# A change to a kernel

A Trainium2 kernel in Tile. Each change is traced through the code before it is run; then its result is given, and at the end why.

## The inputs

From the reference program:

~~~python
D_MODEL = 1024
BATCH = 1
SEQ = 1024
DEPTH = 2
CHUNK = 64
Q_BLOCK = 128
NORM_EPS = 1e-6
MLA_HEADS = 4
MLA_Q_RANK = 256
MLA_KV_RANK = 128
MLA_NOPE = 128
MLA_ROPE = 64
MLA_V = 128
MLA_WIDTH = MLA_HEADS * MLA_V
ROPE_THETA = 10000.0
SSD_HEADS = 8
SSD_HEAD_DIM = 64
SSD_WIDTH = SSD_HEADS * SSD_HEAD_DIM
SSD_GROUPS = 2
SSD_STATE = 128
SSD_CONV = 4
SSD_XBC = SSD_WIDTH + 2 * SSD_GROUPS * SSD_STATE
RWKV_HEADS = 8
RWKV_HEAD_DIM = 64
RWKV_WIDTH = RWKV_HEADS * RWKV_HEAD_DIM
DECAY_LORA = 64
ICLR_LORA = 64
DECAY_SCALE = 0.606531
GN_EPS = 64e-5
D_MIX = MLA_WIDTH + SSD_WIDTH + RWKV_WIDTH
IN_SPLIT_SIZES = (MLA_Q_RANK, MLA_KV_RANK, MLA_ROPE, MLA_WIDTH,
                  SSD_WIDTH, SSD_XBC, SSD_HEADS,
                  RWKV_WIDTH, RWKV_WIDTH, RWKV_WIDTH, DECAY_LORA, ICLR_LORA, RWKV_WIDTH)
D_IN = (MLA_Q_RANK + MLA_KV_RANK + MLA_ROPE + MLA_WIDTH + SSD_WIDTH + SSD_XBC + SSD_HEADS
        + 3 * RWKV_WIDTH + DECAY_LORA + ICLR_LORA + RWKV_WIDTH)
~~~

The reference program's inputs, by name, type and shape:

~~~text
x: float32 [1, 1024, 1024]
c: float32 [1, 1024]
positions: int32 [1, 1024]
ada_w: float32 [2, 1024, 3072]
ada_b: float32 [2, 3072]
norm_w: float32 [2, 1024]
w_in: float32 [2, 1024, 4680]
q_norm_w: float32 [2, 256]
w_uq: float32 [2, 256, 768]
kv_norm_w: float32 [2, 128]
w_ukv: float32 [2, 128, 1024]
conv_w: float32 [2, 4, 1024]
conv_b: float32 [2, 1024]
dt_bias: float32 [2, 8]
a_log: float32 [2, 8]
d_skip: float32 [2, 8]
ssd_norm_w: float32 [2, 512]
mu_rkv: float32 [2, 3, 512]
mu_w: float32 [2, 64]
mu_a: float32 [2, 64]
w0: float32 [2, 512]
w_lora_b: float32 [2, 64, 512]
a0: float32 [2, 512]
a_lora_b: float32 [2, 64, 512]
k_k: float32 [2, 512]
k_a: float32 [2, 512]
r_k: float32 [2, 8, 64]
lnx_w: float32 [2, 512]
lnx_b: float32 [2, 512]
w_out: float32 [2, 1536, 1024]
final_norm_w: float32 [1024]
~~~

## The kernel

This version passes the check below. Parts that the changes do not touch are left out, as marked.

~~~python
from contextlib import ExitStack
import concourse.bass as bass
import concourse.tile as tile
from concourse import bass_utils, mybir
from concourse._compat import with_exitstack
F32 = mybir.dt.float32
F32R = mybir.dt.float32r
I32 = mybir.dt.int32
AF = mybir.ActivationFunctionType
ALU = mybir.AluOpType
AX = mybir.AxisListType
L = 2
P = 128
KT = 8
HT = 512
NEG = -3.0e38
EPS = 1e-6
GN_EPS = 64e-5
DECAY = 0.606531
T_WA = 0
T_R, T_K, T_V, T_G = 1, 5, 9, 13
# ... lines 22 to 26 left out
T_GM = 33
N_TILES = 37
PP_NORM, PP_MUR, PP_MUK, PP_MUV, PP_MUWA = 0, 8, 12, 16, 20
# ... lines 30 to 32 left out
PP_QN, PP_KVN, PP_ADAB = 93, 95, 96
PP_DTB, PP_ALOG, PP_DSK, PP_FN = 120, 128, 136, 144
# ... lines 35 to 41 stand in the diff
    taps = taps or {}
    V, S, G, PE, SP = nc.vector, nc.scalar, nc.gpsimd, nc.tensor, nc.sync
    mark = taps.get("_mark", lambda x: None)
    if "_wrap" in taps:
        V, S, G, PE, SP = (taps["_wrap"](x) for x in (V, S, G, PE, SP))
    cpool = ctx.enter_context(tc.tile_pool(name="cpool", bufs=1))
    lpool = ctx.enter_context(tc.tile_pool(name="lpool", bufs=1))
    sm = ctx.enter_context(tc.tile_pool(name="sm", bufs=3))
    wp = ctx.enter_context(tc.tile_pool(name="wp", bufs=2))
    hp = ctx.enter_context(tc.tile_pool(name="hp", bufs=N_H2))
# ... lines 52 to 57 stand in the diff
    ctr = [0]
    def nm(s):
        ctr[0] += 1
        return f"{s}{ctr[0]}"
    def mk(pool, tag, dshape):
        def f(shape=dshape, dt=F32):
            return pool.tile(list(shape), dt, name=nm(tag), tag=tag)
        return f
    h2 = mk(hp, "h2", (P, HT))
# ... lines 67 to 79 stand in the diff
        return ap.bitcast(F32)
    def bc(ap, axis, n):
        u = ap.unsqueeze(axis)
# ... lines 83 to 85 left out
    def hs_(e):
        return slice(64 * e, 64 * e + 64)
# ... lines 88 to 94 left out
    ones = cst[:, C_ON:C_ON + 128]
# ... lines 96 to 103 left out
    S.activation(cth, craw, AF.Tanh, scale=0.5)
    V.scalar_tensor_tensor(cth, cth, 1.0, craw, op0=ALU.add, op1=ALU.mult)
    V.tensor_scalar(cact, cth, 0.5, None, op0=ALU.mult)
    rope_d = dr.tile([2, P, 1024], F32, name="rope_d", bufs=1)
    def make_rope():
# ... lines 109 to 114 left out
        kk = ru()
        V.tensor_scalar(kk, pos, 0.15915494309189535, 12582912.0, op0=ALU.mult, op1=ALU.add)
# ... lines 117 to 121 left out
        V.tensor_scalar(cc, pos, 1.5707963267948966, None, op0=ALU.add)
        V.tensor_scalar(kk, cc, 3.141592653589793, None, op0=ALU.is_gt)
        V.scalar_tensor_tensor(cc, kk, -6.283185307179586, cc, op0=ALU.mult, op1=ALU.add)
        for t in (pos, cc):
            V.tensor_scalar(t, t, pi, -pi, op0=ALU.min, op1=ALU.max)
            S.activation(t, t, AF.Sin)
# ... lines 128 to 146 stand in the diff
    def rows_bcast(r, pb, dg):
        V.tensor_tensor(dg.rearrange("p (j t) -> p j t", j=4), bc(ident, 1, 4), bc(r, 2, 128), op=ALU.mult)
        mm(pb, ones, dg)
    def sumsq(xs, alloc):
        acc = alloc()
        S.activation(acc, xs[0], AF.Square)
        for kt in range(1, KT):
            t = alloc()
            S.activation(t, xs[kt], AF.Square)
            (V if kt % 2 else G).tensor_tensor(acc, acc, t, op=ALU.add)
        return acc
    def layer_params(l):
        mark("params")
        pp = lpool.tile([P, NPP], F32, name=nm("pp"), tag="pp", bufs=2)
        SP.dma_start(pp, A["pp"][l])
        dp = lpool.tile([P, 96], F32, name=nm("dp"), tag="dp", bufs=2)
# ... lines 163 to 181 left out
        lora = lpool.tile([P, HT], F32, name=nm("lora"), tag="lora")
# ... lines 183 to 188 left out
        d["kc"] = dr.tile([4, 4, P, HT], F32, name=nm("kc"), tag="kc")
        d["kpc"] = dr.tile([2, P, HT], F32, name=nm("kpc"), tag="kpc")
        return d
    def ada(l, d):
        mark("ada")
        pp = d["pp"]
        md = lpool.tile([P, 24], F32, name=nm("md"), tag="md", bufs=2)
        for m in (1, 0, 2):
            acc = ru()
            for kt in range(KT):
                raw = wp.tile([P, 1024], F32, name=nm("wr"), tag="wr")
                SP.dma_start(raw, A["ada"][l, m, kt])
                if kt == 0:
# ... lines 202 to 208 stand in the diff
            V.tensor_tensor(o, pst[:, 0:8], pp[:, PP_ADAB + 8 * m:PP_ADAB + 8 * m + 8], op=ALU.add)
            if m == 1:
                V.scalar_tensor_tensor(o, o, 1.0, pp[:, PP_NORM:PP_NORM + 8], op0=ALU.add, op1=ALU.mult)
        d["B"], d["A"], d["gate"] = md[:, 0:8], md[:, 8:16], md[:, 16:24]
    def load_x(x_d, sl):
        xs = []
        for kt in range(KT):
            t = rt()
            SP.dma_start(t, x_d[:, kt, sl])
            xs.append(t)
# ... lines 219 to 229 stand in the diff
            t = xs[kt]
            V.tensor_tensor(t, t, pb, op=ALU.mult)
            V.tensor_scalar(t, t, d["A"][:, kt:kt + 1], d["B"][:, kt:kt + 1], op0=ALU.mult, op1=ALU.add)
# ... lines 233 to 237 left out
    def proj(pst, wh, wl, xh, xl, nk, w0=0, step=128):
        n = 3 * nk
        i = 0
        for kt in range(nk):
            ws = slice(w0 + kt * step, w0 + kt * step + 128)
# ... lines 243 to 252 stand in the diff
    def silu2(pst, dst, alloc):
        th = alloc()
        S.activation(th, pst, AF.Tanh, scale=0.5)
        V.scalar_tensor_tensor(dst, th, 1.0, pst, op0=ALU.add, op1=ALU.mult)
    def shifted(pst, d, muc, omc, hf, alloc):
        o = alloc()
        mu = d["pp"][:, muc:muc + 1]
        bnd = d["bnd"][:, omc:omc + 1]
        S.activation(o, pst, AF.Identity, scale=d["om"][:, omc:omc + 1])
        V.scalar_tensor_tensor(o[:, 1:HT], pst[:, 0:HT - 1], mu, o[:, 1:HT], op0=ALU.mult, op1=ALU.add)
        if hf == 0:
            V.tensor_scalar(bnd, pst[:, HT - 1:HT], mu, None, op0=ALU.mult)
        else:
# ... lines 266 to 289 stand in the diff
        G.tensor_scalar(lw, lw, -0.5 * DECAY, -0.5 * DECAY, op0=ALU.mult, op1=ALU.add)
        V.tensor_tensor_scan(lw, smask, lw, 0.0, op0=ALU.mult, op1=ALU.add)
        Pt = rt((P, 8, 65))
# ... lines 293 to 295 left out
        S.activation(iP, lw, AF.Exp, scale=-1.0)
        sq = lw
        S.activation(sq, k, AF.Square, scale=pp[:, PP_KK + p:PP_KK + p + 1])
# ... lines 299 to 301 left out
        V.tensor_tensor(m, m, k, op=ALU.mult)
        V.tensor_tensor(th, th, k, op=ALU.mult)
        bv = rk_()
        V.scalar_tensor_tensor(bv, r, pp[:, PP_RK + p:PP_RK + p + 1], m, op0=ALU.mult, op1=ALU.mult)
        BK = ru((P, 8, 2, 64))
        Ge = [ru((P, 8, 2, 64)) for _ in range(2)]
        for e in range(2):
            hs = hs_(e)
            V.tensor_tensor(BK[hs, :, e, :], c8(th)[hs], c8(iP)[hs], op=ALU.mult)
            G.tensor_tensor(BK[hs, :, 1 - e, :], c8(m)[hs], c8(iP)[hs], op=ALU.mult)
            V.scalar_tensor_tensor(Ge[e][hs, :, 0, :], c8(k)[hs], d["nkk"][hs, p:p + 1], Pt[hs, :, 0:64],
                                   op0=ALU.mult, op1=ALU.mult)
# ... lines 314 to 320 stand in the diff
        qd = dr.tile([4, 8, 32], F32, name=nm("qd"), tag="qd")
        for e in range(2):
# ... lines 323 to 329 stand in the diff
        Bm = rk_((P, 8, 64))
        for e in range(2):
# ... lines 332 to 338 stand in the diff
                       Ge[e][hs, 4 * g + c].rearrange("p a t -> p (a t)"))
                S.activation(Ar[hs, cs], pDv[hs, :, 0:64], AF.Copy)
                V.tensor_tensor(Bm[hs, cs], pDv[hs, :, 64:128], bc(minc[hs], 1, 4), op=ALU.mult)
                V.tensor_tensor(Ge[e][ks, cs].rearrange("p c a t -> p c (a t)"), pDv[ks],
# ... lines 343 to 355 stand in the diff
        for e in range(2):
# ... lines 357 to 368 stand in the diff
    def tinv(Ar, qd):
        mark("tinv")
        ad = dr.tile([4, 8, 32, 32], F32, name=nm("ad"), tag="ad")
# ... lines 372 to 384 left out
        iqs = s1(8, "iqs")
        iqm = s1(32, "iqm")
        V.tensor_tensor(iqm.rearrange("p (m s) -> p m s", s=4), iq.rearrange("p (m s) -> p m s", s=4),
# ... lines 388 to 402 stand in the diff
            SP.dma_start(td[:, :, s], TT[32 * s:32 * s + 32])
        T = rk_((P, 8, 64))
        G.memset(T, 0.0)
        tdv = td.rearrange("(a c) m s t -> a (m s) c t", c=8)
# ... lines 407 to 416 stand in the diff
        qb = [slice(64 * e + 32, 64 * e + 64) for e in range(2)]
# ... lines 418 to 422 left out
        for c in range(8):
            for e in range(2):
                mm(w2[qa[e], c], Ws[qb[e], c], T[qb[e], c, 32:64])
        for e in range(2):
            S.activation(T[qa[e], :, 32:64], w2[qa[e]], AF.Copy)
# ... lines 428 to 434 stand in the diff
            if hf == 0:
                V.memset(X[hs, 0, hs], 0.0)
            else:
                V.tensor_copy(X[hs, 0, hs], St[hs, p])
        Y = rk_((P, 8, 64))
# ... lines 440 to 448 stand in the diff
            Z = s1(64, "Z")
            S.activation(Z, pc[:, 0:64], AF.Copy)
# ... lines 451 to 461 stand in the diff
                if dst is not None:
                    V.scalar_tensor_tensor(dst, pc[hs, 128:192], PC[hs, c:c + 1], sp_[hs], op0=ALU.mult, op1=ALU.add)
# ... lines 464 to 470 stand in the diff
        mark("rtail")
        pp = d["pp"]
        mu = s1(8, "mu")
# ... lines 474 to 487 stand in the diff
        pTv = pT.rearrange("p (c t) -> p c t", c=4)
# ... lines 489 to 492 left out
        V.scalar_tensor_tensor(YT, YT, pp[:, PP_LNW + p:PP_LNW + p + 1], u["bv"], op0=ALU.mult, op1=ALU.add)
        V.scalar_tensor_tensor(YT, YT, pp[:, PP_LNB + p:PP_LNB + p + 1], u["sg"], op0=ALU.add, op1=ALU.mult)
        SP.dma_start(yd[2, p], YT)
    def ssd_dt(d, dtT):
# ... lines 497 to 503 stand in the diff
        xx, u, z, z2, q, dt, dA, ac = (sp[:, i] for i in range(8))
# ... lines 505 to 508 left out
        S.activation(u, u, AF.Exp, scale=-1.0)
        V.tensor_scalar(z, u, 2.0, None, op0=ALU.add)
        V.reciprocal(z, z)
        V.tensor_tensor(z, z, u, op=ALU.mult)
        V.tensor_tensor(z2, z, z, op=ALU.mult)
# ... lines 514 to 516 left out
        V.scalar_tensor_tensor(q, q, 1.0, z, op0=ALU.add, op1=ALU.mult)
# ... lines 518 to 524 stand in the diff
        ae = s1(2, "ae")
        V.tensor_copy(ae[0:32], aT[0:32, 63:128:64])
        accd = dr.tile([32, 128], F32, name=nm("accd"), tag="accd")
# ... lines 528 to 534 stand in the diff
        cd = sm.tile([P, 4, 8, 2], F32, name=nm("cd"), tag="cd", bufs=1)
# ... lines 536 to 538 left out
        y.update(dt=v4(dt), ac=v4(ac), e=v4(u), cd=cd, accd=accd)
        return y
    def conv(pst, d, fi, hf):
# ... lines 542 to 548 left out
        acc = b2()
        cw = [d["cvh"][:, 8 + 4 * fi + j:9 + 4 * fi + j] for j in range(4)]
        S.activation(acc, pst, AF.Identity, scale=cw[3], bias=d["cvh"][:, fi:fi + 1])
# ... lines 552 to 558 left out
    def ssd(l, d, H, hf, yd, kpe):
        pp = d["pp"]
        pst = inproj(l, T_KD, H)
        dtT = b2()
# ... lines 563 to 568 stand in the diff
        for g in range(2):
# ... lines 570 to 575 stand in the diff
            src = s["accd"].rearrange("(j h) t -> j h t", j=4)
            for par in range(2):
# ... lines 578 to 586 left out
                S.activation(ABs[i], ABs[i], AF.Exp)
# ... lines 588 to 594 stand in the diff
                h2s = slice(4 * g + 2 * i, 4 * g + 2 * i + 2)
                for q in range(2):
                    js = slice(2 * q, 2 * q + 2)
                    V.tensor_tensor(xdt[q][:, :, 2 * i:2 * i + 2], pv[:, js], bc(s["dt"][:, js, h2s], 3, 64), op=ALU.mult)
# ... lines 599 to 610 stand in the diff
                    cs = slice(128 * j + 64 * par, 128 * j + 64 * par + 64)
                    mm(pcv[hs_(par), j], u["B"][:, cs], u["C"][:, cs])
# ... lines 613 to 618 left out
            for j2 in range(2):
# ... lines 620 to 641 stand in the diff
                    for h in range(4):
                        for par in range(2):
                            rows = hs_(par)
# ... lines 645 to 652 left out
                else:
# ... lines 654 to 670 stand in the diff
            for g in range(2):
                V.scalar_tensor_tensor(t[:, 256 * g:256 * g + 256], pT[:, 256 * g:256 * g + 256], 0.5,
# ... lines 673 to 676 left out
        V.tensor_scalar(ss, ss, 1.0 / 512, EPS, op0=ALU.mult, op1=ALU.add)
        G.tensor_tensor(ss, ss, nhalf[:, 0:4], op=ALU.pow)
# ... lines 679 to 685 stand in the diff
            V.tensor_tensor(o.rearrange("p (f t) -> p f t", f=4), pT.rearrange("p (f t) -> p f t", f=4),
# ... lines 687 to 709 stand in the diff
                sq = t
            else:
                G.tensor_tensor(t, t, sq, op=ALU.add)
                r = rms_fin(t, 1.0 / 256, EPS)
                V.tensor_scalar(m["sq"], r, 192.0 ** -0.5, None, op0=ALU.mult)
        kvh, kvl = b2(dt=F32R), b2(dt=F32R)
        pst = inproj(l, T_KV, H)
        t, t2 = b2(), b2()
# ... lines 718 to 733 stand in the diff
            S.activation(sw[64 * b:64 * b + 32], src[64 * b + 32:64 * b + 64], AF.Copy)
            S.activation(sw[64 * b + 32:64 * b + 64], src[64 * b:64 * b + 32], AF.Copy)
# ... lines 736 to 809 stand in the diff
                Ps = [[], []]
                for a in range(2):
                    qb = 2 * qp + a
                    qs = slice(128 * qb, 128 * qb + 128)
                    n = 128 * (qb + 4 * hf + 1)
                    nb = (n + HT - 1) // HT
                    mx = s1(2, "mx")
# ... lines 817 to 830 stand in the diff
                        banks.append((pst, w))
                    sc = m["sq"][:, qb:qb + 1]
# ... lines 833 to 843 left out
                    rs = s1(1, "rsm")
# ... lines 845 to 853 stand in the diff
                            if last and kk == 1 and a == 0:
# ... lines 855 to 859 left out
                    ph, pl = b2(dt=F32R), b2(dt=F32R)
# ... lines 861 to 865 left out
                    for kk in range(2):
                        a0 = 128 if (last and kk == 1) else 0
# ... lines 868 to 908 stand in the diff
            xs = load_x(x_in, sl)
            if l > 0 and hf == 0:
                ada(l, d)
            H = make_h(d, xs, norm_stat(xs))
# ... lines 913 to 946 stand in the diff
    import numpy as np
# ... lines 948 to 973 left out
    rope = uq[..., 128:].reshape(2, 2, 128, 2, 128).transpose(0, 2, 3, 1, 4)
# ... lines 975 to 980 left out
    pp = [t(i["norm_w"])] + [t(i["mu_rkv"][:, j]) for j in range(3)]
# ... lines 982 to 1022 left out
~~~

## The check

Each version is built for the chip and then run in the instruction-level simulator with its race detector on. The run must end, and the outputs must be finite and agree with the reference within bounds. A version can fail by a data race, a semaphore race, a deadlock, NaN or inf, wrong values, a read of memory that it has not written, or a refusal by the build. The simulator fills memory that was never written with NaN and refuses most reads of bytes that still belong to an earlier tile. Tile gives a tile its slot at its first write; tiles of one tag take their slots in the order in which the code first writes them, while other ready work may be reordered; a deadlock over slots is found when the kernel is built.

## Change 1, to the kernel above

~~~diff
--- before.py
+++ after.py
@@ -35,7 +35,9 @@
 NPP = 152
 C_ID, C_MD, C_SM, C_BO, C_ON, C_IF, C_SG, C_W0, C_S4 = 0, 128, 256, 768, 896, 1024, 1025, 1026, 1282
 NCST = 1286
-N_H2, N_RU, N_RK, N_RT, N_B2 = 16, 11, 11, 12, 21
+N_H2, N_RU, N_RK, N_RT, N_RQ, N_B2 = 16, 8, 8, 9, 3, 29
+PSB = dict(ra=2, ch=1, mf=2, tf=1, sc=2)
+BUD = (50, 65, 65, 55)
 @with_exitstack
 def hybrid_layers_kernel(ctx: ExitStack, tc: tile.TileContext, A, out, taps=None):
     nc = tc.nc
@@ -52,6 +54,7 @@
     rup = ctx.enter_context(tc.tile_pool(name="rup", bufs=N_RU))
     rkp = ctx.enter_context(tc.tile_pool(name="rkp", bufs=N_RK))
     rtp = ctx.enter_context(tc.tile_pool(name="rtp", bufs=N_RT))
+    rqp = ctx.enter_context(tc.tile_pool(name="rqp", bufs=N_RQ))
     bp = ctx.enter_context(tc.tile_pool(name="bp", bufs=N_B2))
     dr = ctx.enter_context(tc.tile_pool(name="dr", bufs=2, space=bass.MemoryType.DRAM))
     ps = ctx.enter_context(tc.tile_pool(name="ps", bufs=2, space=bass.MemoryType.PSUM))
@@ -67,13 +70,14 @@
     ru = mk(rup, "ru", (P, 1024))
     rk_ = mk(rkp, "rk", (P, HT))
     rt = mk(rtp, "rt", (P, HT))
+    rq = mk(rqp, "rq", (P, HT))
     b2 = mk(bp, "b2", (P, HT))
     def s1(n, tag=None, bufs=None):
         if bufs:
             return sm.tile([P, n], F32, name=nm("s"), tag=tag or f"s{n}", bufs=bufs)
         return sm.tile([P, n], F32, name=nm("s"), tag=tag or f"s{n}")
     def bank(tag):
-        return ps.tile([P, HT], F32, name=nm("ps"), tag=tag)
+        return ps.tile([P, HT], F32, name=nm("ps"), tag=tag, bufs=PSB.get(tag, 2))
     def mm(o, lhsT, rhs, start=True, stop=True):
         PE.matmul(o, lhsT, rhs, start=start, stop=stop)
     def f32(ap):
@@ -128,19 +132,19 @@
         V.tensor_scalar(pos, pos, cst[:, C_SG:C_SG + 1], None, op0=ALU.mult)
         SP.dma_start(rope_d[0], cc)
         SP.dma_start(rope_d[1], pos)
+    def wt(tag, dt=F32):
+        return wp.tile([P, 1024], dt, name=nm(tag), tag=tag)
     def split_w(src):
-        raw = wp.tile([P, 1024], F32, name=nm("wr"), tag="wr")
+        raw, hi, lo = wt("wr"), wt("wh", F32R), wt("wl", F32R)
         SP.dma_start(raw, src)
-        lo = wp.tile([P, 1024], F32R, name=nm("wl"), tag="wl")
-        hi = wp.tile([P, 1024], F32R, name=nm("wh"), tag="wh")
         S.activation(hi, raw, AF.Copy)
         G.tensor_tensor(lo, raw, f32(hi), op=ALU.subtract)
         return hi, lo
-    def rms_fin(acc, mean_scale, eps):
-        pst = bank("tr")
+    def rms_fin(acc, mean_scale, eps, tag="tf"):
+        pst = bank(tag)
         for j in range(4):
             mm(pst[:, j:j + 1], acc[:, 128 * j:128 * j + 128], ones[:, 0:1])
-        r = s1(4)
+        r = s1(4, "rms" + tag, 2)
         V.tensor_scalar(r, pst[:, 0:4], mean_scale, eps, op0=ALU.mult, op1=ALU.add)
         G.tensor_tensor(r, r, nhalf[:, 0:4], op=ALU.pow)
         return r
@@ -202,7 +206,7 @@
                     V.tensor_scalar(acc, raw, cact[:, 0:1], None, op0=ALU.mult)
                 else:
                     V.scalar_tensor_tensor(acc, raw, cact[:, kt:kt + 1], acc, op0=ALU.mult, op1=ALU.add)
-            pst = bank("tr")
+            pst = bank("tf")
             for j in range(8):
                 mm(pst[:, j:j + 1], acc[:, 128 * j:128 * j + 128], ones[:, 0:1])
             o = md[:, 8 * m:8 * m + 8]
@@ -219,11 +223,11 @@
         return xs
     def norm_stat(xs):
         mark("h")
-        return rms_fin(sumsq(xs, rt), 1.0 / 1024, EPS)
+        return rms_fin(sumsq(xs, rt), 1.0 / 1024, EPS, "ra")
     def make_h(d, xs, r):
         mark("h")
         hh, hl = [], []
-        pb = bank("sc")
+        pb = bank("ra")
         rows_bcast(r, pb, rt())
         for kt in range(KT):
             a, b = h2(dt=F32R), h2(dt=F32R)
@@ -243,10 +247,10 @@
             for w, x in ((wh, xh), (wh, xl), (wl, xh)):
                 mm(pst, w[:, ws], x[kt], start=(i == 0), stop=(i == n - 1))
                 i += 1
-    def inproj(l, ti, H):
+    def inproj(l, ti, H, tag="mf"):
         mark("inproj")
         wh, wl = split_w(A["w_in"][l, ti])
-        pst = bank("mm")
+        pst = bank(tag)
         proj(pst, wh, wl, H[0], H[1], KT)
         mark("evac")
         return pst
@@ -266,24 +270,24 @@
             V.tensor_tensor(o[:, 0:1], o[:, 0:1], bnd, op=ALU.add)
         return o
     def rwkv_in(l, d, H, hf):
-        wa = shifted(inproj(l, T_WA, H), d, PP_MUWA, 12, hf, rk_)
+        wa = shifted(inproj(l, T_WA, H, "ra"), d, PP_MUWA, 12, hf, rk_)
         S.activation(wa[0:64], wa[0:64], AF.Tanh)
         return wa
     def c8(ap):
         return ap.rearrange("p (c t) -> p c t", c=8)
     def rwkv_unit(l, d, H, hf, p, wa, yd):
         pp = d["pp"]
-        r = shifted(inproj(l, T_R + p, H), d, PP_MUR + p, p, hf, rt)
-        k = shifted(inproj(l, T_K + p, H), d, PP_MUK + p, 4 + p, hf, rt)
-        v = shifted(inproj(l, T_V + p, H), d, PP_MUV + p, 8 + p, hf, rt)
+        r = shifted(inproj(l, T_R + p, H, "ra"), d, PP_MUR + p, p, hf, rt)
+        k = shifted(inproj(l, T_K + p, H, "ra"), d, PP_MUK + p, 4 + p, hf, rt)
+        v = shifted(inproj(l, T_V + p, H, "ra"), d, PP_MUV + p, 8 + p, hf, rt)
         mark("rprep")
         u = {}
         fs = slice(128 * p, 128 * p + 128)
-        pw = bank("tr")
+        pw = bank("ra")
         mm(pw, d["lora"][0:64, fs], wa[0:64])
         lw = rt()
         S.activation(lw, pw, AF.Tanh, scale=0.5, bias=d["w0a0h"][:, p:p + 1])
-        pa = bank("tr")
+        pa = bank("ra")
         mm(pa, d["lora"][64:128, fs], wa[64:128])
         th = rt()
         S.activation(th, pa, AF.Tanh, scale=0.5, bias=d["w0a0h"][:, 4 + p:5 + p])
@@ -314,7 +318,7 @@
             V.tensor_tensor(Ge[e][hs, :, 1, :], c8(r)[hs], Pt[hs, :, 1:65], op=ALU.mult)
         PC = s1(8, "PC")
         V.tensor_copy(PC, Pt[:, :, 64])
-        pq = bank("tr")
+        pq = bank("ra")
         mm(pq[0:2, :], bones[:, 0:128:64], sq)
         qr = rt()
         S.activation(qr[0:2], pq[0:2], AF.Copy)
@@ -323,7 +327,7 @@
             qv = qr[e:e + 1].rearrange("o (c b t) -> o c b t", c=8, b=2)
             for b in range(2):
                 SP.dma_start(qd[2 * e + b].unsqueeze(0), qv[:, :, b])
-        pbn = bank("tr")
+        pbn = bank("ra")
         mm(pbn, bones, bv)
         V.tensor_tensor(bv, pbn, v, op=ALU.mult)
         Ar = rk_((P, 8, 64))
@@ -332,7 +336,7 @@
             hs, ks = hs_(e), hs_(1 - e)
             for g in range(2):
                 cs = slice(4 * g, 4 * g + 4)
-                pD = bank("tr")
+                pD = bank("ra")
                 pDv = pD.rearrange("p (c t) -> p c t", c=4)
                 for c in range(4):
                     mm(pDv[:, c], BK[hs, 4 * g + c].rearrange("p a t -> p (a t)"),
@@ -343,13 +347,12 @@
                                 bc(mD[ks], 1, 4), op=ALU.mult)
         BT = ru((P, 8, 128))
         for g in range(2):
-            pT = bank("tr")
+            pT = bank("ra")
             for c in range(4):
                 PE.transpose(pT[:, 128 * c:128 * c + 128], BK[:, 4 * g + c].rearrange("p a t -> p (a t)"), ident)
             S.activation(BT[:, 4 * g:4 * g + 4], pT.rearrange("p (c t) -> p c t", c=4), AF.Copy)
         X = ru((P, 8, 128))
-        X2 = ru((P, 8, 128))
-        pT = bank("tr")
+        pT = bank("ra")
         for c in range(4):
             PE.transpose(pT[:, 128 * c:128 * c + 128], v[:, 128 * c:128 * c + 128], ident)
         pTv = pT.rearrange("p (c t) -> p c t", c=4)
@@ -357,12 +360,11 @@
             for par in range(2):
                 src = pTv[hs_(par), :, hs_(e)]
                 S.activation(X[hs_(1 - e), par::2, hs_(e)], src, AF.Copy)
-                S.activation(X2[hs_(1 - e), par::2, hs_(e)], src, AF.Copy)
-        u.update(PC=PC, G=Ge, bv=bv, Bm=Bm, BT=BT, X=X, X2=X2)
+        u.update(PC=PC, G=Ge, bv=bv, Bm=Bm, BT=BT, X=X)
         u["T"] = tinv(Ar, qd)
         mark("sg")
         sg = rk_()
-        silu2(inproj(l, T_G + p, H), sg, rt)
+        silu2(inproj(l, T_G + p, H, "ra"), sg, rt)
         u["sg"] = sg
         Y = chain(d, u, hf, p)
         tail(d, p, u, Y, yd, hf)
@@ -388,15 +390,15 @@
                         bc(sel4, 1, 8), op=ALU.mult)
         V.tensor_reduce(iqs, iqm.rearrange("p (m s) -> p m s", s=4), axis=AX.X, op=ALU.add)
         V.tensor_tensor(Q, Q, bc(iq, 1, 32), op=ALU.mult)
-        W = rt((P, 32, 8))
+        W = rq((P, 32, 8))
         S.activation(W.rearrange("p t m -> p (t m)"), w0c, AF.Copy)
-        tmp = rt((P, 2, 256))
+        tmp = rq((P, 2, 256))
         for k in range(31):
             n, m = 31 - k, k // 4 + 1
             tv = tmp[:, k % 2, 0:n * m].rearrange("p (a b) -> p a b", a=n)
             V.tensor_tensor(tv, bc(Q[:, k, k + 1:32], 2, m), bc(W[:, k, 0:m], 1, n), op=ALU.mult)
             V.tensor_tensor(W[:, k + 1:32, 0:m], W[:, k + 1:32, 0:m], tv, op=ALU.add)
-        TT = rt((P, 8, 32))
+        TT = rq((P, 8, 32))
         V.tensor_tensor(TT, W.rearrange("p t m -> p m t"), bc(iqs, 2, 32), op=ALU.mult)
         td = dr.tile([32, 8, 4, 32], F32, name=nm("td"), tag="td")
         for s in range(4):
@@ -407,10 +409,10 @@
         for e in range(2):
             for b in range(2):
                 SP.dma_start(T[64 * e + 32 * b:64 * e + 32 * b + 32, :, 32 * b:32 * b + 32], tdv[2 * e + b])
-        T1 = rt((P, 8, 32))
+        T1 = rq((P, 8, 32))
         V.transpose(T1, T[:, :, 0:32])
-        Ws = rt((P, 8, 32))
-        pm = bank("tr")
+        Ws = rq((P, 8, 32))
+        pm = bank("ch")
         w1 = pm[:, 0:256].rearrange("p (c t) -> p c t", c=8)
         w2 = pm[:, 256:512].rearrange("p (c t) -> p c t", c=8)
         qa = [slice(64 * e, 64 * e + 32) for e in range(2)]
@@ -428,7 +430,7 @@
         return T
     def chain(d, u, hf, p):
         mark("chain")
-        X, X2, BT, Bm, T, Ge, PC = (u[k] for k in ("X", "X2", "BT", "Bm", "T", "G", "PC"))
+        X, BT, Bm, T, Ge, PC = (u[k] for k in ("X", "BT", "Bm", "T", "G", "PC"))
         St = d["St"]
         for e in range(2):
             hs = hs_(e)
@@ -440,9 +442,11 @@
         for c in range(8):
             pc = bank("ch")
             sp_ = s1(64, "SP")
+            X2 = s1(128, "X2", 2)
             for e in range(2):
-                hs = hs_(e)
+                hs, ks = hs_(e), hs_(1 - e)
                 G.tensor_scalar(sp_[hs], X[hs, c, hs], PC[hs, c:c + 1], None, op0=ALU.mult)
+                G.tensor_copy(X2[ks, hs], X[ks, c, hs])
             for e in range(2):
                 hs = hs_(e)
                 mm(pc[hs, 0:64], Ge[e][:, c, 0], X[:, c, hs])
@@ -451,11 +455,11 @@
             for e in range(2):
                 hs = hs_(e)
                 mm(pc[hs, 64:128], T[hs, c], Z[hs])
-            S.activation(X2[0:64, c, 0:64], pc[0:64, 64:128], AF.Copy)
-            V.tensor_copy(X2[64:128, c, 64:128], pc[64:128, 64:128])
+            S.activation(X2[0:64, 0:64], pc[0:64, 64:128], AF.Copy)
+            V.tensor_copy(X2[64:128, 64:128], pc[64:128, 64:128])
             for e in range(2):
                 hs = hs_(e)
-                mm(pc[hs, 128:192], BT[:, c, hs], X2[:, c, hs])
+                mm(pc[hs, 128:192], BT[:, c, hs], X2[:, hs])
             for e in range(2):
                 hs = hs_(e)
                 dst = X[hs, c + 1, hs] if c < 7 else (St[hs, p] if hf == 0 else None)
@@ -464,7 +468,7 @@
             for e in range(2):
                 hs = hs_(e)
                 mm(pc[hs, 192:256], Ge[e][:, c, 1], X[:, c, hs], stop=False)
-                mm(pc[hs, 192:256], Bm[hs, c], X2[hs, c, hs], start=False)
+                mm(pc[hs, 192:256], Bm[hs, c], X2[hs, hs], start=False)
             S.activation(Y[:, c], pc[:, 192:256], AF.Copy)
         return Y
     def tail(d, p, u, Y, yd, hf):
@@ -474,14 +478,14 @@
         V.tensor_reduce(mu, Y, axis=AX.X, op=ALU.add)
         V.tensor_scalar(mu, mu, -1.0 / 64, None, op0=ALU.mult)
         V.tensor_tensor(Y, Y, bc(mu, 2, 64), op=ALU.add)
-        sq = rt((P, 8, 64))
+        sq = rq((P, 8, 64))
         S.activation(sq, Y, AF.Square)
         rs = s1(8, "rs")
         V.tensor_reduce(rs, sq, axis=AX.X, op=ALU.add)
         V.tensor_scalar(rs, rs, 1.0 / 64, GN_EPS, op0=ALU.mult, op1=ALU.add)
         G.tensor_tensor(rs, rs, nhalf, op=ALU.pow)
         V.tensor_tensor(Y, Y, bc(rs, 2, 64), op=ALU.mult)
-        pT = bank("tr")
+        pT = bank("ch")
         for c in range(4):
             PE.transpose(pT[:, 128 * c:128 * c + 128], Y[:, 2 * c:2 * c + 2].rearrange("p c i -> p (c i)"), ident)
         YT = sq.rearrange("p c t -> p (c t)")
@@ -497,7 +501,7 @@
         mark("ssd_dt")
         pp = d["pp"]
         y = {}
-        pst = bank("tr")
+        pst = bank("tf")
         for j in range(4):
             PE.transpose(pst[:, 8 * j:8 * j + 8], dtT[64:72, 128 * j:128 * j + 128], ident[64:72, 64:72])
         sp = sm.tile([P, 8, 32], F32, name=nm("dts"), tag="dts", bufs=1)
@@ -518,7 +522,7 @@
         V.tensor_scalar(xx, xx, 0.0, None, op0=ALU.max)
         V.scalar_tensor_tensor(dt, q, 2.0, xx, op0=ALU.mult, op1=ALU.add)
         V.tensor_tensor(v4(dA), v4(dt), bc(d["a"], 1, 4), op=ALU.mult)
-        pst = bank("tr")
+        pst = bank("tf")
         PE.transpose(pst[0:32, 0:128], dA, ident)
         aT = sm.tile([P, 128], F32, name=nm("aT"), tag="aT", bufs=1)
         V.tensor_tensor_scan(aT[0:32], smask[0:32, 0:128], pst[0:32, 0:128], 0.0, op0=ALU.mult, op1=ALU.add)
@@ -528,7 +532,7 @@
         aed = dr.tile([1, 64], F32, name=nm("aed"), tag="aed")
         SP.dma_start(accd, aT[0:32])
         SP.dma_start(aed.rearrange("o (a b) -> (o a) b", b=2), ae[0:32])
-        pst = bank("tr")
+        pst = bank("tf")
         PE.transpose(pst[:, 0:32], aT[0:32], ident[0:32, 0:32])
         V.tensor_copy(ac, pst[:, 0:32])
         S.activation(u, ac, AF.Exp)
@@ -563,6 +567,7 @@
         S.activation(kpe[0:64], pst[0:64], AF.Copy)
         S.activation(dtT[64:72], pst[64:72], AF.Copy)
         s = ssd_dt(d, dtT)
+        yield 6
         dsk = pp[:, PP_DSK:PP_DSK + 8]
         ys = [None, None]
         jt = slice(0, 4)
@@ -570,6 +575,7 @@
             u = {}
             for key, fi in (("xa", 2 * g), ("xb", 2 * g + 1), ("B", 4 + g), ("C", 6 + g)):
                 u[key] = conv(inproj(l, T_XBC + fi, H), d, fi, hf)
+                yield 5
             mark("ssd")
             hh = slice(4 * g, 4 * g + 4)
             ABs = [b2((P, 2, 4, 64)) for _ in range(2)]
@@ -588,7 +594,7 @@
             S.activation(de, de, AF.Exp)
             xdt, xD, xde = ([b2((P, 2, 4, 64)) for _ in range(2)] for _ in range(3))
             for i, key in enumerate(("xa", "xb")):
-                pT = bank("tr")
+                pT = bank("tf")
                 for j in range(4):
                     PE.transpose(pT[:, 128 * j:128 * j + 128], u[key][:, 128 * j:128 * j + 128], ident)
                 pv = pT.rearrange("p (j h t) -> p j h t", j=4, h=2)
@@ -599,12 +605,12 @@
                     V.tensor_tensor(xD[q][:, :, 2 * i:2 * i + 2], pv[:, js], bc(bc(dsk[:, h2s], 1, 2), 3, 64), op=ALU.mult)
             for q in range(2):
                 G.tensor_tensor(xde[q], xdt[q], bc(de[:, 2 * q:2 * q + 2], 3, 64), op=ALU.mult)
-            pT = bank("tr")
+            pT = bank("tf")
             for j in range(4):
                 PE.transpose(pT[:, 128 * j:128 * j + 128], u["B"][:, 128 * j:128 * j + 128], ident)
             Bt = b2((P, 4, 128))
             S.activation(Bt, pT.rearrange("p (j t) -> p j t", j=4), AF.Copy)
-            pcb = bank("tr")
+            pcb = bank("tf")
             pcv = pcb[:, 0:256].rearrange("p (j t) -> p j t", j=4)
             for j in range(4):
                 for par in range(2):
@@ -620,22 +626,23 @@
                 pyo = bank("sc")
                 pov = pyo.rearrange("p (j x) -> p j x", j=2)
                 for j in (2 * j2, 2 * j2 + 1):
+                    pst = bank("tf")
                     for par in range(2):
                         c = 8 * hf + 2 * j + par
                         rows = hs_(par)
                         cs = slice(128 * j + 64 * par, 128 * j + 64 * par + 64)
                         if c > 0:
                             mm(pov[rows, j % 2], u["C"][:, cs], d["Sg"][g])
-                        pst = bank("ch")
-                        mm(pst[:, 0:256], Bt[rows, j], xde[j2][rows, j % 2].rearrange("p h t -> p (h t)"))
+                        po = pst[:, 256 * par:256 * par + 256]
+                        mm(po, Bt[rows, j], xde[j2][rows, j % 2].rearrange("p h t -> p (h t)"))
                         Sn = d["Sg"][g]
                         if c > 0:
                             G.tensor_tensor(Sn.rearrange("p (h t) -> p h t", h=4),
                                             Sn.rearrange("p (h t) -> p h t", h=4),
                                             bc(s["cd"][:, j, hh, par], 2, 64), op=ALU.mult)
-                            V.tensor_tensor(Sn, Sn, pst[:, 0:256], op=ALU.add)
+                            V.tensor_tensor(Sn, Sn, po, op=ALU.add)
                         else:
-                            V.tensor_copy(Sn, pst[:, 0:256])
+                            V.tensor_copy(Sn, po)
                 pyd = bank("sc")
                 pdv = pyd.rearrange("p (j h t) -> p j h t", j=2, h=4)
                 for j in range(2):
@@ -654,17 +661,20 @@
                     V.tensor_tensor(y, pov4, ev, op=ALU.mult)
                 V.tensor_tensor(y, y, pdv, op=ALU.add)
                 G.tensor_tensor(y, y, xD[j2], op=ALU.add)
+                yield 6
+                mark("ssd")
         zt = []
         for f in range(4):
             z = b2()
             silu2(inproj(l, T_Z + f, H), z, b2)
             zt.append(z)
+            yield 5
         mark("ssdtail")
-        ss = s1(4, "ss")
+        ss = s1(4, "ssb", 2)
         yz = []
         for j in range(4):
             cs = slice(128 * j, 128 * j + 128)
-            pT = bank("tr")
+            pT = bank("tf")
             for f in range(4):
                 PE.transpose(pT[:, 128 * f:128 * f + 128], zt[f][:, cs], ident)
             t = b2()
@@ -679,7 +689,7 @@
         for j in range(4):
             t = yz[j]
             V.tensor_scalar(t, t, ss[:, j:j + 1], None, op0=ALU.mult)
-            pT = bank("tr")
+            pT = bank("tf")
             for f in range(4):
                 PE.transpose(pT[:, 128 * f:128 * f + 128], t[:, 128 * f:128 * f + 128], ident)
             o = b2()
@@ -687,23 +697,24 @@
                             bc(pp[:, PP_SNW:PP_SNW + 4], 2, 128), op=ALU.mult)
             SP.dma_start(yd[1].rearrange("f p t -> p f t")[:, :, 128 * j:128 * j + 128],
                          o.rearrange("p (f t) -> p f t", f=4))
+        yield 4
     def split(src_ap, hi, lo, scale=1.0, eng=None):
         S.activation(hi, src_ap, AF.Copy, scale=scale)
         if scale == 1.0:
             (eng or V).tensor_tensor(lo, src_ap, f32(hi), op=ALU.subtract)
         else:
             V.scalar_tensor_tensor(lo, src_ap, scale, f32(hi), op0=ALU.mult, op1=ALU.subtract)
-    def mla_latent(l, d, H, gd):
+    def mla_latent(l, d, H, gd, m):
         pp = d["pp"]
-        m = {}
         qh, ql = [b2(dt=F32R) for _ in range(2)], [b2(dt=F32R) for _ in range(2)]
-        m["sq"] = s1(4, "sqs")
+        m["sq"] = s1(4, "sqs", 2)
         sq = None
         for f in range(2):
             pst = inproj(l, T_Q + f, H)
             w = pp[:, PP_QN + f:PP_QN + f + 1]
             S.activation(qh[f], pst, AF.Identity, scale=w)
             V.scalar_tensor_tensor(ql[f], pst, w, f32(qh[f]), op0=ALU.mult, op1=ALU.subtract)
+            yield 5
             t = b2()
             S.activation(t, pst, AF.Square)
             if f == 0:
@@ -718,16 +729,11 @@
         S.activation(t2, pst, AF.Square)
         S.activation(t, pst, AF.Identity, scale=pp[:, PP_KVN:PP_KVN + 1])
         r = rms_fin(t2, 1.0 / 128, EPS)
-        pb = bank("tr")
+        pb = bank("tf")
         rows_bcast(r, pb, t2)
         V.tensor_tensor(t, t, pb, op=ALU.mult)
         split(t, kvh, kvl, eng=G)
-        for f in range(4):
-            o = b2()
-            silu2(inproj(l, T_GM + f, H), o, b2)
-            SP.dma_start(gd[f], o)
         m.update(qh=qh, ql=ql, kvh=kvh, kvl=kvl)
-        return m
     def rope_apply(src, n, cos, sin, tmp):
         sw = b2()
         for b in range(n // 64):
@@ -736,74 +742,80 @@
         V.tensor_tensor(tmp[0:n], src[0:n], cos[0:n], op=ALU.mult)
         G.tensor_tensor(sw[0:n], sw[0:n], sin[0:n], op=ALU.mult)
         V.tensor_tensor(tmp[0:n], tmp[0:n], sw[0:n], op=ALU.add)
-    def mla(l, d, m, kpe, hf, gd, yd):
+    def mla(l, d, H, m, kpe, hf, gd, yd):
         mark("rope")
         sl = slice(HT * hf, HT * hf + HT)
         cos, sin = b2(), b2()
         SP.dma_start(cos, rope_d[0, :, sl])
         SP.dma_start(sin, rope_d[1, :, sl])
-        KH, KL = ru(dt=F32R), ru(dt=F32R)
-        QS = [b2(dt=F32R) for _ in range(4)]
-        wr, wh, wl = b2(), b2(dt=F32R), b2(dt=F32R)
-        SP.dma_start(wr, A["w_rope"][l])
-        split(wr, wh, wl, eng=G)
+        KH, KL = [None, None], [None, None]
+        for a in range(hf + 1):
+            KH[a], KL[a] = b2(dt=F32R), b2(dt=F32R)
         if hf == 1:
-            G.dma_start(KH[:, 0:HT], d["kpc"][0])
-            G.dma_start(KL[:, 0:HT], d["kpc"][1])
+            G.dma_start(KH[0], d["kpc"][0])
+            G.dma_start(KL[0], d["kpc"][1])
         t = b2()
         rope_apply(kpe, 64, cos, sin, t)
-        S.activation(KH[0:64, sl], t[0:64], AF.Copy)
-        S.activation(KH[64:128, sl], t[0:64], AF.Copy)
-        V.tensor_tensor(KL[0:64, sl], t[0:64], f32(KH[0:64, sl]), op=ALU.subtract)
-        V.tensor_tensor(KL[64:128, sl], t[0:64], f32(KH[0:64, sl]), op=ALU.subtract)
+        S.activation(KH[hf][0:64], t[0:64], AF.Copy)
+        S.activation(KH[hf][64:128], t[0:64], AF.Copy)
+        V.tensor_tensor(KL[hf][0:64], t[0:64], f32(KH[hf][0:64]), op=ALU.subtract)
+        V.tensor_tensor(KL[hf][64:128], t[0:64], f32(KH[hf][0:64]), op=ALU.subtract)
         if hf == 0:
-            SP.dma_start(d["kpc"][0], f32(KH[:, 0:HT]))
-            SP.dma_start(d["kpc"][1], f32(KL[:, 0:HT]))
-        for rti in range(2):
-            pst = bank("mm")
-            proj(pst, wh, wl, m["qh"], m["ql"], 2, w0=256 * rti)
-            t = b2()
-            rope_apply(pst, 128, cos, sin, t)
-            q0, q1 = QS[2 * rti], QS[2 * rti + 1]
-            S.activation(q0[0:64], t[0:64], AF.Copy)
-            V.tensor_tensor(q0[64:128], t[0:64], f32(q0[0:64]), op=ALU.subtract)
-            S.activation(q1[64:128], t[64:128], AF.Copy)
-            V.tensor_tensor(q1[0:64], t[64:128], f32(q1[64:128]), op=ALU.subtract)
+            SP.dma_start(d["kpc"][0], f32(KH[0]))
+            SP.dma_start(d["kpc"][1], f32(KL[0]))
+        QS = []
         for h in range(4):
+            if h % 2 == 0:
+                mark("rope")
+                if h > 0:
+                    cos, sin = b2(), b2()
+                    SP.dma_start(cos, rope_d[0, :, sl])
+                    SP.dma_start(sin, rope_d[1, :, sl])
+                wr, wh, wl = wt("wr"), wt("wh", F32R), wt("wl", F32R)
+                SP.dma_start(wr[:, 0:512], A["w_rope"][l])
+                split(wr[:, 0:512], wh[:, 0:512], wl[:, 0:512], eng=G)
+                pst = bank("mf")
+                proj(pst, wh, wl, m["qh"], m["ql"], 2, w0=128 * h)
+                t = b2()
+                rope_apply(pst, 128, cos, sin, t)
+                q0, q1 = b2(dt=F32R), b2(dt=F32R)
+                S.activation(q0[0:64], t[0:64], AF.Copy)
+                V.tensor_tensor(q0[64:128], t[0:64], f32(q0[0:64]), op=ALU.subtract)
+                S.activation(q1[64:128], t[64:128], AF.Copy)
+                V.tensor_tensor(q1[0:64], t[64:128], f32(q1[64:128]), op=ALU.subtract)
+                QS += [q0, q1]
+                yield 4
+            o = b2()
+            silu2(inproj(l, T_GM + h, H), o, b2)
+            SP.dma_start(gd[h], o)
+            yield 5
             mark("mlaproj")
-            wr, wh, wl = b2(), b2(dt=F32R), b2(dt=F32R)
-            SP.dma_start(wr, A["w_mla"][l, h])
-            split(wr, wh, wl, eng=G)
+            wr, wh, wl = wt("wr"), wt("wh", F32R), wt("wl", F32R)
+            SP.dma_start(wr[:, 0:512], A["w_mla"][l, h])
+            split(wr[:, 0:512], wh[:, 0:512], wl[:, 0:512], eng=G)
             qh, ql = b2(dt=F32R), b2(dt=F32R)
-            kh, kl = ru(dt=F32R), ru(dt=F32R)
-            vh, vl = ru((P, 8, 128), F32R), ru((P, 8, 128), F32R)
-            vs = slice(4 * hf, 4 * hf + 4)
-            def fl(t):
-                return t[:, 0:4].rearrange("p j x -> p (j x)")
+            kh, kl, vh, vl = ([b2(dt=F32R) for _ in range(hf + 1)] for _ in range(4))
             if hf == 1:
-                G.dma_start(kh[:, 0:HT], d["kc"][h, 0])
-                G.dma_start(kl[:, 0:HT], d["kc"][h, 1])
-                G.dma_start(fl(vh), d["kc"][h, 2])
-                G.dma_start(fl(vl), d["kc"][h, 3])
-            pst = bank("mm")
+                for i, t in enumerate((kh, kl, vh, vl)):
+                    G.dma_start(t[0], d["kc"][h, i])
+            pst = bank("mf")
             proj(pst, wh, wl, m["qh"], m["ql"], 2)
             split(pst, qh, ql)
-            pst = bank("mm")
+            pst = bank("mf")
             proj(pst, wh, wl, [m["kvh"]], [m["kvl"]], 1, w0=256)
-            split(pst, kh[:, sl], kl[:, sl])
-            pst = bank("mm")
+            split(pst, kh[hf], kl[hf])
+            pst = bank("mf")
             for j in range(4):
                 cs = slice(128 * j, 128 * j + 128)
                 o = pst[:, cs]
                 mm(o, m["kvh"][:, cs], wh[:, 384:512], stop=False)
                 mm(o, m["kvh"][:, cs], wl[:, 384:512], start=False, stop=False)
                 mm(o, m["kvl"][:, cs], wh[:, 384:512], start=False)
-            split(pst.rearrange("p (j x) -> p j x", j=4), vh[:, vs], vl[:, vs])
+            split(pst, vh[hf], vl[hf])
             if hf == 0:
-                SP.dma_start(d["kc"][h, 0], f32(kh[:, 0:HT]))
-                SP.dma_start(d["kc"][h, 1], f32(kl[:, 0:HT]))
-                SP.dma_start(d["kc"][h, 2], f32(fl(vh)))
-                SP.dma_start(d["kc"][h, 3], f32(fl(vl)))
+                for i, t in enumerate((kh, kl, vh, vl)):
+                    SP.dma_start(d["kc"][h, i], f32(t[0]))
+            yield 5
             mark("attn")
             for qp in range(2):
                 nk = 2 * (qp + 2 * hf) + 2
@@ -817,14 +829,14 @@
                     banks = []
                     for b in range(nb):
                         w = min(HT, n - HT * b)
-                        ks = slice(HT * b, HT * b + w)
+                        ks = slice(0, w)
                         pst = bank("sc")
                         o = pst[:, 0:w]
-                        mm(o, qh[:, qs], kh[:, ks], stop=False)
-                        mm(o, qh[:, qs], kl[:, ks], start=False, stop=False)
-                        mm(o, ql[:, qs], kh[:, ks], start=False, stop=False)
-                        mm(o, QS[h][:, qs], KH[:, ks], start=False, stop=False)
-                        mm(o, QS[h][:, qs], KL[:, ks], start=False)
+                        mm(o, qh[:, qs], kh[b][:, ks], stop=False)
+                        mm(o, qh[:, qs], kl[b][:, ks], start=False, stop=False)
+                        mm(o, ql[:, qs], kh[b][:, ks], start=False, stop=False)
+                        mm(o, QS[h][:, qs], KH[b][:, ks], start=False, stop=False)
+                        mm(o, QS[h][:, qs], KL[b][:, ks], start=False)
                         if b == nb - 1:
                             V.memset(pst[0:64, w - 64:w], NEG)
                         V.tensor_reduce(mx[:, b:b + 1], o, axis=AX.X, op=ALU.max)
@@ -845,9 +857,9 @@
                     V.reciprocal(rs, sums[:, 0:1])
                     for pt, w in Ps[a]:
                         V.tensor_scalar(pt[:, 0:w], pt[:, 0:w], rs, None, op0=ALU.mult)
-                pav = bank("mm")
+                pav = bank("mf")
                 for k in range(0, nk, 2):
-                    pT = bank("tr")
+                    pT = bank("tf")
                     last = k == nk - 2
                     for kk in range(2):
                         for a in range(2):
@@ -868,41 +880,76 @@
                         cs = slice(256 * kk + a0, 256 * kk + 256)
                         o = pav[:, a0:256]
                         st, en = (k + kk == 0), (last and kk == 1)
-                        mm(o, vh[:, k + kk], ph[:, cs], start=st, stop=False)
-                        mm(o, vh[:, k + kk], pl[:, cs], start=False, stop=False)
-                        mm(o, vl[:, k + kk], ph[:, cs], start=False, stop=en)
+                        vt, vc = (k + kk) // 4, slice(128 * ((k + kk) % 4), 128 * ((k + kk) % 4) + 128)
+                        mm(o, vh[vt][:, vc], ph[:, cs], start=st, stop=False)
+                        mm(o, vh[vt][:, vc], pl[:, cs], start=False, stop=False)
+                        mm(o, vl[vt][:, vc], ph[:, cs], start=False, stop=en)
                 gt = sm.tile([P, 256], F32, name=nm("gt"), tag="gt", bufs=1)
                 qsl = slice(256 * qp, 256 * qp + 256)
                 SP.dma_start(gt, gd[h][:, qsl])
                 V.tensor_tensor(gt, gt, pav[:, 0:256], op=ALU.mult)
                 SP.dma_start(yd[0, h][:, qsl], gt)
-    def outproj(l, d, yd, br, xo):
+                yield 2 * (hf + 1)
+    def outproj(l, d, x_in, yd, sl, store):
         mark("ysplit")
-        yh, yl = [], []
-        scale = 1.0 if br == 1 else 0.5
-        for kt in range(4):
-            a, b = h2(dt=F32R), h2(dt=F32R)
-            t = rt()
-            SP.dma_start(t, yd[br, kt])
-            split(t, a, b, scale=scale, eng=G)
-            yh.append(a)
-            yl.append(b)
-        mark("outproj")
-        for j in range(4):
-            wh, wl = split_w(A["w_out"][l, br, j])
-            for n in range(2):
-                f = 2 * j + n
-                pst = bank("mm")
-                proj(pst, wh, wl, yh, yl, 4, w0=512 * n)
-                V.scalar_tensor_tensor(xo[f], pst, d["gate"][:, f:f + 1], xo[f], op0=ALU.mult, op1=ALU.add)
+        xo = []
+        first = True
+        for br in (1, 0, 2):
+            yh, yl = [], []
+            scale = 1.0 if br == 1 else 0.5
+            for kt in range(4):
+                t, a, b = b2(), b2(dt=F32R), b2(dt=F32R)
+                SP.dma_start(t, yd[br, kt])
+                split(t, a, b, scale=scale, eng=G)
+                yh.append(a)
+                yl.append(b)
+            for j in range(4):
+                mark("outproj")
+                wh, wl = split_w(A["w_out"][l, br, j])
+                for n in range(2):
+                    f = 2 * j + n
+                    if first:
+                        t = b2()
+                        V.tensor_copy(t[:, 0:1], f32(yh[3][:, 0:1]))
+                        SP.dma_start(t, x_in[:, f, sl])
+                        xo.append(t)
+                    pst = bank("mf")
+                    proj(pst, wh, wl, yh, yl, 4, w0=512 * n)
+                    V.scalar_tensor_tensor(xo[f], pst, d["gate"][:, f:f + 1], xo[f], op0=ALU.mult, op1=ALU.add)
+                    if br == 2 and store is not None:
+                        SP.dma_start(store[:, f, sl], xo[f])
+                yield 5
+            first = False
+        if store is None:
+            mark("final")
+            r = rms_fin(sumsq(xo, rt), 1.0 / 1024, EPS)
+            pb = bank("sc")
+            rows_bcast(r, pb, rt())
+            for kt in range(KT):
+                t = rt()
+                V.scalar_tensor_tensor(t, xo[kt], d["pp"][:, PP_FN + kt:PP_FN + kt + 1], pb, op0=ALU.mult, op1=ALU.mult)
+                SP.dma_start(out[:, kt, sl], t)
+    def filler(l, d, H, hf, gd, yd, prev):
+        kpe = b2()
+        yield from ssd(l, d, H, hf, yd, kpe)
+        if prev is not None:
+            yield from outproj(*prev)
+        m = {}
+        yield from mla_latent(l, d, H, gd, m)
+        yield from mla(l, d, H, m, kpe, hf, gd, yd)
+    def run(gen, budget):
+        used = 0
+        for c in gen:
+            used += c
+            if used >= budget:
+                return
     x_in = A["x"]
-    ds = []
+    prev = None
     for l in range(L):
         d = layer_params(l)
         if l == 0:
             ada(l, d)
             make_rope()
-        ds.append(d)
         x_out = dr.tile([P, KT, 1024], F32, name=nm("x_d"), bufs=1) if l + 1 < L else None
         for hf in range(2):
             sl = slice(HT * hf, HT * hf + HT)
@@ -913,34 +960,17 @@
             yd = dr.tile([3, 4, P, HT], F32, name=nm("yd"), tag="yd")
             gd = dr.tile([4, P, HT], F32, name=nm("gd"), tag="gd")
             wa = rwkv_in(l, d, H, hf)
+            fill = filler(l, d, H, hf, gd, yd, prev)
             for p in range(4):
                 rwkv_unit(l, d, H, hf, p, wa, yd)
-            kpe = b2()
-            ssd(l, d, H, hf, yd, kpe)
-            m = mla_latent(l, d, H, gd)
-            mla(l, d, m, kpe, hf, gd, yd)
+                run(fill, BUD[2 * l + hf])
+            run(fill, 1e9)
             if f"yd{l}" in taps:
                 for br in range(3):
                     SP.dma_start(taps[f"yd{l}"][br, :, :, sl], yd[br])
-            xo = [h2() for _ in range(KT)]
-            for kt in range(KT):
-                SP.dma_start(xo[kt], x_in[:, kt, sl])
-            outproj(l, d, yd, 2, xo)
-            outproj(l, d, yd, 1, xo)
-            outproj(l, d, yd, 0, xo)
-            if x_out is not None:
-                for kt in range(KT):
-                    SP.dma_start(x_out[:, kt, sl], xo[kt])
-            else:
-                mark("final")
-                r = rms_fin(sumsq(xo, rt), 1.0 / 1024, EPS)
-                pb = bank("sc")
-                rows_bcast(r, pb, rt())
-                for kt in range(KT):
-                    t = rt()
-                    V.scalar_tensor_tensor(t, xo[kt], d["pp"][:, PP_FN + kt:PP_FN + kt + 1], pb, op0=ALU.mult, op1=ALU.mult)
-                    SP.dma_start(out[:, kt, sl], t)
+            prev = (l, d, x_in, yd, sl, x_out)
         x_in = x_out
+    run(outproj(*prev), 1e9)
 _OFF = dict(q_lat=0, kv_lat=256, k_pe=384, g_mla=448, z=960, xbc=1472, dt=2496, r=2504, k=3016, v=3528,
             w_lo=4040, a_lo=4104, g_rwkv=4168)
 def _layout(i):
~~~

### Trace

**Step 1, the hunks in order.**
- Constants: ru 11→8, rk 11→8, rt 12→9, new rq 3, b2 21→29. `PSB` sets banks per tag; `BUD` sets budgets.
- Pools: `rqp`/`rq` added; `bank` takes `bufs=PSB.get(tag, 2)`.
- `split_w`, `wt`: same three wp tags, tile calls moved. `rms_fin`: bank tag argument, r in tag "rms"+tag with 2 slots.
- `ada`, `norm_stat`, `make_h`, `inproj`, `rwkv_in`, `rwkv_unit`: bank tags become ra/tf/mf.
- `rwkv_unit`, `chain`: the ru tile X2 is replaced by a per-chunk `s1(128, "X2", 2)` filled by GpSimd.
- `tinv`, `tail`: W, tmp, TT, T1, Ws and sq go from rt to rq; banks become ch.
- `ssd`: generator; both parities share one tf bank. `mla_latent`, `mla`: generators; K/V halves in b2, weights in wp.
- `outproj`: all branches in one generator, operands and xo in b2. `filler`, `run`: interleave it with the rwkv units; `prev` defers the output projection.

**Step 2, PSUM total.** ra 2 + ch 1 + mf 2 + tf 1 + sc 2 = 8 banks of 2 KiB, and the partition has 8. No printed line still asks for "mm" or "tr".

**Step 3, SBUF total.** Main pools before: h2 32 + ru 44 + rk 22 + rt about 24 + b2 about 43 = about 165 KiB. After: 32 + 32 + 16 + about 18 + 6 + about 59 = about 163 KiB. The X2 pair adds 1 KiB and the new small tags little, so growth is nil or small.

**Step 4, X2 per chunk.** Are all bytes of the [128,128] tile written before `mm(pc[hs, 128:192], BT[:, c, hs], X2[:, hs])`? For e=0, `G.tensor_copy(X2[ks, hs], X[ks, c, hs])` writes rows 64–127, columns 0–63; e=1 writes rows 0–63, columns 64–127. The diagonal blocks come from `S.activation(X2[0:64, 0:64], ...)` and `V.tensor_copy(X2[64:128, 64:128], ...)`. All four quarters are covered. In X, later state writes touch only `X[hs, c + 1, hs]`, so the copied v blocks stay intact. GpSimd reads and writes SBUF here, which is legal.

**Step 5, shared tf bank in `ssd`.** par 0 uses `Bt[rows, j]` on rows 0–63, par 1 on rows 64–127, and both write all output partitions of one bank. The Trainium skill's PSUM page says different row tiles writing one bank × quadrant together collide. Can they overlap? Between them stands the Vector read of `po` (par 0), from the same bank. That read waits for matmul 0, and the bank-level tracking makes matmul 1 wait for the read. The second `start=True` clears bits, not data, and each output is one complete matmul. No overlap results.

**Step 6, deferred output projection.** Layer 1 half 0 loads `x_out[..., 0:512]`, stored by `outproj` inside layer 0 half 1's filler, which `run(fill, 1e9)` exhausts. Columns 512–1023 are stored in layer 1 half 0's filler, before half 1 loads. md and pp have `bufs=2`, so layer 0's gate survives. `run` returning does not close the generator, since `fill` still holds it.

**Step 7, b2 peak.** In attention at hf=1: m 6, KH/KL 4, one QS pair 2, qh/ql 2, kh/kl/vh/vl 8, probability tiles 4, ph/pl 2, giving 28 of 29 on the printed lines. The allocations of the probability tiles are left out, so 4 is an estimate. `outproj`: kpe 1, xo 8, yh/yl 8, t 1 = 18. No printed overflow.

**Step 8, h2.** H takes 8 × 2 = 16 of 16. The former xo tiles no longer use it, and the old H has no reader after the filler is exhausted.

**Step 9, rt with 9 slots.** Which tiles are live at the start of a half? `load_x` runs `t = rt()` then `SP.dma_start(t, x_d[:, kt, sl])` for kt = 0..7, and returns all eight: 8 slots held.

Then `norm_stat` calls `rms_fin(sumsq(xs, rt), 1.0 / 1024, EPS, "ra")`. In `sumsq`, `acc = alloc()` is first written by `S.activation(acc, xs[0], AF.Square)`: slot 9. At kt=1, `t = alloc()` and `S.activation(t, xs[1], AF.Square)` need slot 10.

Can any of the nine be released before that write?
- acc is read and written by `tensor_tensor(acc, acc, t, op=ALU.add)` at kt=1, which needs this very t, and later by `rms_fin`.
- xs[0] is not finished after its square: `make_h` takes `t = xs[kt]` and runs `V.tensor_tensor(t, t, pb, op=ALU.mult)`, then the affine step. The same holds for xs[1]..xs[7].
- pb comes from `rows_bcast(r, pb, rt())`, r comes from `rms_fin`, and r needs the complete acc.

The cycle is: t waits for a slot; a slot waits for the `make_h` use of some xs; that waits for pb, r and acc; acc waits for t. Squares at kt=2..7 meet the same need.

**Step 10, testing that count.** Does another pool serve these tiles? The tuple `N_H2, N_RU, N_RK, N_RT, N_RQ, N_B2 = 16, 8, 8, 9, 3, 29` gives N_RT = 9, and `rt = mk(rtp, "rt", (P, HT))` uses one tag in that pool. `load_x` is unchanged and `alloc` is still `rt`. The old N_RT of 12 held the 10 tiles with 2 to spare, so the old kernel is consistent with this count. Moving tinv and tail tiles to rq lowers the demand of the rwkv unit, but not that of the norm.

Could reordering help? Tiles of one tag are first written in code order, so all eight xs and acc take their slots before t. No schedule avoids it.

**Step 11, remaining places.** `tinv` on rq: W and tmp are 2 live, then W and TT; T1 and Ws come after W and tmp are done. In the final norm xo is in b2, so `sumsq(xo, rt)` holds only 2 rt tiles. ru in a unit shows BK, two Ge, BT and X, 5 of 8, with the rest left out. wp tags: two slots each, and the halves of `mla` weights are consumed before the next two requests.

**Step 12, weighing.** The finding of step 9 is met at layer 0, half 0, before any projection, and is certain on every schedule: ten rt tiles must coexist in nine slots. The other doubts (the left-out b2 and ru allocations) are merely possible and come later. The forecast is a slot deadlock, which the build should find.

Verdict before the run: it deadlocks (chance of passing: 4 in 100).

### Result

The version deadlocked.

~~~text
DeadlockException: Deadlock detected!
Tile rt58_271 (needed by I-272, InstActivation from kernel.py::159) is waiting for a slot of tag 'rt' of pool 'rtp' (bufs=9); all of that tag's slots are held by rt49_253, rt50_255, rt51_257, rt52_259, rt53_261, rt54_263, rt55_265, rt56_267, rt57_269.
Tile lora1983_10241 (needed by I-10242, InstDMACopy from kernel.py::187) is waiting for a slot of tag 'lora' of pool 'lpool' (bufs=1); all of that tag's slots are held by lora5_114.
Tile wr148_741 (needed by I-744, InstDMACopy from kernel.py::139) is waiting for a slot of tag 'wr' of pool 'wp' (bufs=2); all of that tag's slots are held by wr102_460, wr97_425.
Tile wh98_426 (needed by I-429, InstActivation from kernel.py::140) is waiting for a slot of tag 'wh' of pool 'wp' (bufs=2); all of that tag's slots are held by wh88_355, wh93_391.
If the tiles on a line above must be live at the same time, raise bufs= for their tag or give some of them another tag.
  line 1048, in kernel: with _tile.TileContext(nc) as tc:
~~~

## Trying a fix

Step 9 found this fault. The holders rt49_253 to rt57_269 are its eight xs and acc, and rt58_271 is the kt=1 square of `sumsq`. The repair must move or fit two norm tiles; `rk_` has the same shape and eight slots, and costs no SBUF. The final norm holds xo in b2.

~~~diff
--- before.py
+++ after.py
@@ -224,5 +224,5 @@
     def norm_stat(xs):
         mark("h")
-        return rms_fin(sumsq(xs, rt), 1.0 / 1024, EPS, "ra")
+        return rms_fin(sumsq(xs, rk_), 1.0 / 1024, EPS, "ra")
     def make_h(d, xs, r):
         mark("h")
~~~

With acc and t in rk, rt holds eight xs, and the tile for `rows_bcast` is the ninth of nine. The rk demand at that point is two of eight, with the previous unit's tiles finished. No space is added. What remains is the peak of rt, rk and ru in `rwkv_unit` and of b2 in the filler, partly on left-out lines, which the first deadlock may have hidden. That is a moderate risk. Chance of passing: 72 in 100.

The patched version passed the check.

The pass confirms that eight x tiles plus the tile of `rows_bcast` fit nine `rt` slots, and that the interleaved body builds and runs; it does not confirm the exact peaks on left-out lines, and it was not run on a chip. The patch cures the fault. The wait moves with the tiles: the next norm's `acc` and squares now take `rk` slots, which a unit may still hold, instead of `rt` slots. The try says that two norm tiles must be moved or fitted; ten tiles exceed nine slots by one, so moving either `acc` or the squares would already meet the count, and the patch moves both. `sumsq(xo, rt)` needs no mending, since xo sits in `b2`.

## Why change 1 failed

The rule that decides the case is that a tile holds its slot until its last accessor. It comes from the code's dependencies and the build's message. Before the change, `N_RT` = 12 protected the norm: it had two slots beyond the ten tiles, although `load_x` and `sumsq` were the same.

On a chip. The build stops while the instructions are being ordered, so no program exists and nothing reaches a chip.

The trace in hindsight. Step 9 decided it, and step 10 checked it against `N_RT` = 9 and the unchanged `load_x`; both hold.

Step 7 guessed four probability tiles from left-out lines, and step 11's ru count of 5 of 8 also leaves lines out. The failing version could not test either. The patched version changes no slot or bank count and passes, so the `b2` and `ru` slots suffice and the check found no second fault behind the first. The pass does not show that the peaks are exactly 28 and 5.

To carry over. When a change lowers a tag's slot count, recount every user of that tag, including functions the diff leaves alone. Add the tiles held until a later result to the accumulator and scratch tile that produce that result.
